# A change to a kernel

A Trainium2 kernel in Tile for eight cores. Each change is traced through the code before it is run; then its result is given, and at the end why.

## The inputs

From the reference program:

~~~python
D_MODEL = 1024
BATCH = 1
SEQ = 256
DEPTH = 2
GRID_W = 64
CTX_LEN = 256
N_EVEN = (DEPTH + 1) // 2
N_ODD = DEPTH // 2
EPS = 1e-6
ROPE_BASE = 10000.0
CHUNK = 128
Q_BLOCK = 128
RET_HEADS = 8
RET_DK = 64
RET_DV = 64
RET_WIDTH = RET_HEADS * RET_DV
SSD_HEADS = 8
SSD_HEADDIM = 64
SSD_INNER = SSD_HEADS * SSD_HEADDIM
SSD_GROUPS = 2
SSD_STATE = 128
SSD_CONV = 5
CONV_CH = SSD_INNER + 2 * SSD_GROUPS * SSD_STATE
IN0_SPLITS = [RET_WIDTH, 2 * RET_WIDTH, 3 * RET_WIDTH, 4 * RET_WIDTH, 4 * RET_WIDTH + SSD_INNER, 4 * RET_WIDTH + SSD_INNER + CONV_CH]
IN0_WIDTH = 4 * RET_WIDTH + SSD_INNER + CONV_CH + 2 * SSD_HEADS
MIX0_WIDTH = RET_WIDTH + SSD_INNER
MLA_HEADS = 16
QK_NOPE = 64
QK_ROPE = 32
V_HEAD = 64
KV_RANK = 256
Q_RANK = 768
IN1_WIDTH = Q_RANK + KV_RANK + QK_ROPE
MLA_WIDTH = MLA_HEADS * V_HEAD
_FF_CEIL = -(-8 * D_MODEL // 3)
D_FF = -(-_FF_CEIL // 256) * 256
kernel_name = 'hybrid_retention_ssd_mla_prefix_dit'
~~~

## The kernel

This version passes the check below. Parts that the changes do not touch are left out, as marked.

~~~python
import numpy as np
import ml_dtypes
import concourse.bass as bass
from concourse import mybir
from contextlib import ExitStack
ALL = ("core_a", "core_b", "hbm")
GROUPS = [list(range(8))]
A = mybir.ActivationFunctionType
O = mybir.AluOpType
X = mybir.AxisListType.X
BF = mybir.dt.bfloat16
HF = mybir.dt.float16
F32 = mybir.dt.float32
EPS = 1e-6
SM = 96.0**-0.5
LNEXP = "natural_log_exp_and_others"
SILU = "silu_and_others"
RSQRT = "abs_reciprocal_sqrt_and_small"
TAGS = {
    "wo0": "W16", "wmo": "W16", "wmi": "WMI", "oall2": "WMI",
    "wg0": "WG", "wg1": "WG", "wu0": "WU", "wu1": "WU",
    "wa1": "E1", "ag0c": "E1", "ag1": "E1",
    "wa2": "E2", "ag0l": "E2", "part1": "E2",
    "aT": "E0", "part0c": "E0", "red1": "E0",
    "labc": "L4", "red0c": "L4",
    "wa0": "A4", "part0l": "A4",
    "red0l": "diag",
    "ofin": "xo", "hid0c": "H", "hid1": "H", "rcvQ": "L4x", "mAg": "L4x", "wkp": "A4",
    "pexp0": "wB", "pexp1": "wC", "pexp2": "wqk", "pexp3": "wsw",
    "pT0": "Dm", "pT1": "e2", "pT2": "mret", "pT3": "mrx",
    "wqn": "M", "wqp": "PR", "osend": "PSx", "oall": "PRx",
    "kn": "sgz", "vv": "conv2", "qn": "raw0", "qp": "raw1",
# ... lines 33 to 50 left out
def rope_angles(rot_dim):
    t = np.arange(256)
    n = rot_dim // 4
    inv = 10000.0 ** (-np.arange(n, dtype=np.float32) / n)
    ang = np.concatenate([(t // 64)[:, None] * inv, (t % 64)[:, None] * inv], -1).astype(np.float32)
    return np.cos(ang).T, np.sin(ang).T
def f16_consts():
    t = np.arange(128)[:, None]
    i = np.arange(128)[None, :]
    masks = np.zeros((128, 128))
    masks[64:, 64:] = 1.0 / 512
    return np.concatenate([np.eye(128), np.full((128, 128), 1.0 / 1024), i >= t, i <= t, masks], 1).astype(np.float16)
# ... lines 63 to 77 left out
def kernel(tc, ins, outs):
# ... lines 79 to 84 left out
    with ExitStack() as es:
# ... lines 86 to 90 left out
        ET = mybir.EngineType
        es.enter_context(tc.manual_schedule(engines={ET.Activation, ET.SP, ET.Pool, ET.PE, ET.DVE}))
        def ps(shape, dt=F32, name="p"):
            return pp.tile(shape, dt, tag="ps", name=name)
        class _SB:
            def tile(self, shape, dt, name):
                return sbp.tile(shape, dt, name=name, tag=TAGS.get(name, name))
        sb = _SB()
        V, S, G = nc.vector, nc.scalar, nc.gpsimd
        mm = nc.tensor.matmul
        act = S.activation
        sync_dep = mybir.DependencyInfo(mybir.DependencyClass.Sync, mybir.DependencyReason.DATA)
        def gate(inst, *on):
            for o in on:
                tc.add_manual_dep(inst.ins, o.ins.name, sync_dep)
        def dma(out, in_, eng=None):
            return (eng or nc.sync).dma_start(out=out, in_=in_)
        def load(shape, dt, src, name, eng=None):
            t = sb.tile(shape, dt, name=name)
            dma(t[:], src, eng)
            return t
        class Exchanges:
            def __init__(self, outs_, n):
                self.stack = es.enter_context(ExitStack())
                self.cc = self.stack.enter_context(tc.collective(replica_groups=GROUPS, shared_outs=[o[:] for o in outs_], sems=n))
                self.free = iter(self.cc.sems)
            def send(self, out, in_, **pattern):
                sem = next(self.free)
                return sem, self.cc.remote_dma_broadcast_einops(out, in_, remote_sem=sem, **pattern), out
            def gather(self, out, in_):
                return self.send(out, in_, repeat="R p f -> S p R f")
            def scatter(self, out, in_):
                return self.send(out, in_, rearrange="R p S f -> S p R f")
            def receive(self, sent):
                for sem, inc, out in sent:
                    self.cc.wait_inc(sem, inc, acquire=[out])
            def close(self):
                self.stack.close()
        def warm(n):
            p = ps([128, 512], name="pwarm")
            for i in range(n):
                mm(p[:], ident, wrm[:], start=True, stop=True)
        xo = sb.tile([64, 1024], BF, name="xo")
        dma(xo[0:32, :], ins["ctx"][0])
        nc.scalar.preload_act_table_set(LNEXP)
        dma(xo[32:64, :], ins["x"][0], S)
        cond = sb.tile([128, 2], BF, name="cond")
        dma(cond[:, 0:1], ins["c_ctx"][:].rearrange("(p o) -> p o", o=1), G)
        dma(cond[:, 1:2], ins["c"][0].rearrange("(p o) -> p o", o=1), G)
        idt = load([128, 128], HF, cb_d[:, 0:128], "idt")
        ident = idt[:]
        wa0 = load([128, 2048], BF, ins["w_ada"][0][:, 0:2048], "wa0")
        brow = sb.tile([48, 2, 128], BF, name="brow")
        dma(brow[:], ins["b_ada"][:, :].rearrange("l (t p) -> t l p", p=128), S)
        par = sb.tile([128, 8], BF, name="par")
        for i, nm in enumerate(("ret_decay_logit", "ssd_dt_bias", "ssd_a_log")):
            dma(par[:, 2 * i : 2 * i + 2], ins[nm][0].rearrange("d h -> h d").to_broadcast([128, 2]), G)
        dma(par[:, 6:7], ins["ssd_d"][:].to_broadcast([128, 1]), G)
        pid = nc.sync.partition_id()
        grp = pid // 4
        win = ins["ret_ssd_w_in"][0].rearrange("(k p) n -> p k n", p=128)
        wdt = load([128, 8, 16], BF, win[:, :, 3584:3600], "wdt")
        oneh = load([128, 8], BF, oneh_d[bass.ds(pid, 1), :].to_broadcast([128, 8]), "oneh")
        wtm = sb.tile([128, 8, 194], BF, name="wtm")
        load_tm = lambda i: dma(wtm[:, :, 64 * i : 64 * i + 64], win[:, :, bass.ds(pid * 64 + 1024 + 512 * i, 64)])
        load_tm(0)
        load_tm(1)
        load_tm(2)
        c_one = sb.tile([128, 1], F32, name="c_one")
        G.memset(c_one[:], 1.0)
        c_l8 = sb.tile([128, 1], F32, name="c_l8")
        G.memset(c_l8[:], float(np.log(0.125)))
        epst = sb.tile([128, 3], F32, name="epst")
        for i, e_ in enumerate((EPS, EPS / 4, EPS * 0.75)):
            G.memset(epst[:, i : i + 1], e_)
        c_eps, c_eps4, c_eps34 = (epst[:, i : i + 1] for i in range(3))
        epsS = sb.tile([128, 1], F32, name="epsS")
        G.memset(epsS[0:64, :], 1.0)
        G.memset(epsS[64:128, :], EPS)
        Dm = sb.tile([128, 2, 256], F32, name="Dm")
        G.iota(Dm[:], [[-128, 2], [1, 256]], 0, -1, allow_small_or_imprecise_dtypes=True)
        raw = []
        for c in range(3):
            r_ = sb.tile([128, 2, 260], HF, name=f"raw{c}")
# ... lines 175 to 177 left out
        onesF = sb.tile([128, 128], HF, name="onesF")
        G.memset(onesF[:], 1.0)
        wrm = sb.tile([128, 512], HF, name="wrm")
        G.memset(wrm[:], 0.0)
        sc = sb.tile([128, 2], F32, name="sc")
        scb = sb.tile([128, 2], HF, name="scb")
        def ada(pa, t0, w, ntile, w0=0):
            for t in range(ntile):
                mm(pa[:, t0 + t, :], w[:, 128 * (w0 + t) : 128 * (w0 + t) + 128], scb[:], start=True, stop=True)
        def rms_bcast(sq_list, T, eps, name, dt=F32):
            p = ps([128, T], name="prms")
            for i, s_ in enumerate(sq_list):
                mm(p[:], ones, s_, start=i == 0, stop=i == len(sq_list) - 1)
            r = sb.tile([128, T], dt, name=name)
            act(r[:], p[:], A.Abs_reciprocal_sqrt, bias=eps)
            return r
        ss = sb.tile([64, 2], F32, name="ss")
        sqj = sb.tile([64, 1024], BF, name="sqj")
        act(sqj[:, 0:512], xo[:, 0:512], A.Square, accum_out=ss[:, 0:1])
        V.tensor_tensor_reduce(sqj[:, 512:1024], xo[:, 512:1024], xo[:, 512:1024], 1.0 / 1024, EPS, O.mult, O.add, ss[:, 1:2])
        rt = sb.tile([64, 1], F32, name="rt")
        act(rt[:], ss[:, 0:1], A.Ln, scale=1.0 / 1024, bias=ss[:, 1:2])
        act(rt[:], rt[:], A.Exp, scale=-0.5)
        act(sc[:], cond[:], A.Exp, scale=-1.0)
        xn = sb.tile([64, 1024], HF, name="xn")
        xsnd = sb.tile([128, 8, 64], HF, name="xsnd")
        for hf in range(2):
            V.tensor_scalar(xn[:, 512 * hf : 512 * hf + 512], xo[:, 512 * hf : 512 * hf + 512], rt[:], None, O.mult)
        pxs = []
        for hf in range(2):
            pxs.append(ps([128, 4, 64], HF, name="pxs"))
            for d in range(4):
                nc.tensor.transpose(pxs[hf][:, d, :], xn[:, 512 * hf + 128 * d : 512 * hf + 128 * d + 128], ident[0:64, 0:64])
        V.tensor_scalar(sc[:], sc[:], 1.0, None, O.add)
        V.reciprocal(sc[:], sc[:])
        V.tensor_tensor(scb[:], sc[:], cond[:], O.mult)
        V.tensor_copy(xsnd[:, 0:4, :], pxs[0][:])
        pA = ps([128, 16, 2], name="padaA")
        ada(pA, 0, wa0, 16)
        act(xsnd[:, 4:8, :], pxs[1][:], A.Copy)
        mA = sb.tile([128, 16, 2], F32, name="mA")
        V.tensor_copy(mA[:], pA[:])
        idb = sb.tile([64, 64], BF, name="idb")
        V.tensor_copy(idb[:], ident[0:64, 0:64])
        pbr = ps([128, 96], BF, name="pbr")
        for l in range(2):
            nc.tensor.transpose(pbr[:, 48 * l : 48 * l + 48], brow[:, l, :], idb[0:48, 0:48])
        pxo = ps([128, 8, 64], BF, name="pxo")
        for d in range(8):
            nc.tensor.transpose(pxo[:, d, :], xo[:, 128 * d : 128 * d + 128], idb[:])
        hT = sb.tile([128, 8, 64], F32, name="hT")
        hT_i = act(hT[:], pxo[:], A.Copy)
        warm(8)
        bT = sb.tile([128, 96], F32, name="bT")
        V.tensor_copy(bT[:], pbr[:])
        V.tensor_scalar(bT[:, 8:16], bT[:, 8:16], 1.0, None, O.add)
        mAg = sb.tile([128, 8, 32], F32, name="mAg")
        aT = sb.tile([128, 8, 512], HF, name="aT")
# ... lines 236 to 244 left out
        wqk = sb.tile([128, 8, 128], BF, name="wqk")
        gate(dma(wqk[:, :, 0:64], win[:, :, bass.ds(pid * 64, 64)]), hT_i)
        dma(wqk[:, :, 64:128], win[:, :, bass.ds(pid * 64 + 512, 64)])
        cwr = sb.tile([6, 384], BF, name="cwr")
# ... lines 249 to 263 left out
        wnv = sb.tile([128, 8], BF, name="wnv")
        dma(wnv[0:64, :], ins["ret_gn_w"][0].rearrange("(r p) -> p r", p=64))
        dma(wnv[64:128, :], ins["ssd_norm_w"][0].rearrange("(r p) -> p r", p=64))
        wo0 = sb.tile([128, 8, 1024], BF, name="wo0")
# ... lines 268 to 270 left out
        def load_cols(nm, l, g=None):
            w = sb.tile([128, 8, 352], BF, name=f"w{nm[0]}{l}")
            i = dma(w[:], ins[f"w_ffn_{nm}"][l].rearrange("(k p) n -> p k n", p=128))
            if g is not None:
                gate(i, g)
            return w
        def load_down(l, g=None):
            wd = sb.tile([128, 3, 1024], BF, name=f"wd{l}")
            i = dma(wd[:, 0:2, :], ins["w_ffn_down"][l][0:256, :].rearrange("(k p) n -> p k n", p=128))
            if g is not None:
                gate(i, g)
            dma(wd[0:96, 2, :], ins["w_ffn_down"][l][256:352, :])
            return wd
        parf = sb.tile([128, 8], F32, name="parf")
        V.tensor_copy(parf[:, 0:7], par[:, 0:7])
        lg = sb.tile([128, 2], F32, name="lg")
        t1 = sb.tile([128, 2], F32, name="t1")
# ... lines 288 to 290 left out
        nega = sb.tile([128, 2], F32, name="nega")
        act(nega[:], parf[:, 4:6], A.Exp)
        V.scalar_tensor_tensor(lg[:], parf[:, 0:2], 0.0, t1[:], O.min, O.subtract)
        nlgb = sb.tile([128, 1], F32, name="nlgb")
# ... lines 295 to 297 left out
        mret = sb.tile([128, 512], F32, name="mret")
        mrx = sb.tile([128, 512], F32, name="mrx")
        e1 = sb.tile([128, 512], F32, name="e1")
        e2 = sb.tile([128, 512], F32, name="e2")
        xb = sb.tile([128, 2], F32, name="xb")
# ... lines 303 to 305 left out
        tdt = sb.tile([128, 16, 8], F32, name="tdt")
        V.tensor_tensor(tdt[:], wdt[:].rearrange("p k (d h) -> p (k d) h", h=8), oneh[:].unsqueeze(1).to_broadcast([128, 16, 8]), O.mult)
        wdo = sb.tile([128, 8, 2], F32, name="wdo")
        V.tensor_reduce(wdo[:].rearrange("p k d -> p (k d)"), tdt[:], X, O.add)
        V.tensor_copy(wtm[:, :, 192:194], wdo[:])
        m0a = sb.tile([128, 16, 2], F32, name="m0a")
# ... lines 312 to 322 left out
        diagD = sb.tile([128, 128], HF, name="diagD")
# ... lines 324 to 327 left out
        wsw = sb.tile([128, 8, 4, 32], BF, name="wsw")
# ... lines 329 to 332 left out
        gz = sb.tile([128, 4, 128], HF, name="gz")
        vtm = sb.tile([128, 4, 64], HF, name="vtm")
        pdt = sb.tile([128, 4, 2], F32, name="pdt")
# ... lines 336 to 347 left out
        cwf = sb.tile([128, 3, 6], F32, name="cwf")
        V.tensor_copy(cwf[:], pcw[:])
        dt_ = sb.tile([128, 4, 2], F32, name="dt_")
        ax = sb.tile([128, 4, 2], F32, name="ax")
# ... lines 352 to 361 left out
        qT = sb.tile([64, 512], HF, name="qT")
        kT = sb.tile([64, 512], HF, name="kT")
        act(qT[:, 0:256], pqk[0:64, 0:256], A.Copy)
        act(kT[:, 0:256], pqk[64:128, 0:256], A.Copy)
        ra = sb.tile([128, 256], HF, name="ra")
        rb = sb.tile([128, 256], HF, name="rb")
        V.tensor_tensor(ra[:], pqk[:, 256:512], cosR, O.mult)
        V.tensor_tensor(rb[:], psw[:], sinR, O.mult)
        la = sb.tile([128, 4, 2], F32, name="la")
        V.tensor_tensor(la[:], dt_[:], nega[:].unsqueeze(1).to_broadcast([128, 4, 2]), O.mult)
        lah = sb.tile([128, 8], HF, name="lah")
        V.tensor_copy(lah[:], la[:].rearrange("p t d -> p (t d)"))
        labc = sb.tile([128, 8, 128], HF, name="labc")
# ... lines 375 to 378 left out
        ddt = sb.tile([128, 4], F32, name="ddt")
        V.tensor_tensor(ddt[:], dt_[:, :, 0], dt_[:, :, 1], O.subtract)
        diag = sb.tile([128, 3, 5, 128], HF, name="diag")
        for c in (1, 2, 0):
            G.tensor_tensor(diag[:, c], ident.unsqueeze(1).to_broadcast([128, 5, 128]), cwf[:, c, 0:5].unsqueeze(2).to_broadcast([128, 5, 128]), O.mult)
        wsel = sb.tile([128, 4, 128], HF, name="wsel")
        for t in range(4):
            G.tensor_scalar(wsel[:, t, :], triu, ddt[:, t : t + 1], dt_[:, t, 1:2], O.mult, O.add)
        def inproj_cm(c, w):
            pr = ps([128, 256 if c == 0 else 512], name="praw")
            if c == 0:
                for s in range(2):
                    for k in range(8):
                        mm(pr[64 * s : 64 * s + 64, :], w[:, k, :], aT[:, k, 256 * s : 256 * s + 256], start=k == 0, stop=k == 7)
            else:
                for k in range(8):
                    mm(pr[:], w[:, k, :], aT[:, k, :], start=k == 0, stop=k == 7)
            return pr
        def conv_mm(c):
            pc = ps([128, 256 if c == 0 else 512], name="pconv")
            for j in range(5):
                mm(pc[:], diag[:, c, j, :], raw[c][:, 0, j : j + 256] if c == 0 else raw[c][:, :, j : j + 256], start=j == 0, stop=j == 4)
            return pc
        def scores(kt_ap, qt_ap, t0, s):
            p = ps([128, 2, 256], name="psc")
            for a in range(2):
                mm(p[:, a, :], kt_ap[:, 128 * (t0 + a) : 128 * (t0 + a) + 128], qt_ap[:, 256 * s : 256 * s + 256], start=True, stop=True)
            return p
# ... lines 407 to 422 left out
        cc_ = sb.tile([128, 4, 2], F32, name="cc_")
        V.tensor_copy(cc_[:], pcc[:])
        ncc = sb.tile([128, 4, 2], F32, name="ncc")
        V.tensor_scalar(ncc[:], pcc[:], -1.0, None, O.mult)
        ecc = sb.tile([128, 2, 2], F32, name="ecc")
        act(ecc[:], cc_[:, 2:4, :], A.Exp)
        tot = sb.tile([128, 2], F32, name="tot")
        V.tensor_copy(tot[:, 0:1], Rf[:, 0, 255:256])
        V.tensor_copy(tot[:, 1:2], Rb[:, 0, 0:1])
        wx = sb.tile([128, 2, 2], F32, name="wx")
# ... lines 433 to 435 left out
        M = sb.tile([128, 4, 256], HF, name="M")
        eb = sb.tile([128, 4, 128], F32, name="eb")
        def blk(R_, t, bb):
            return R_[:, t // 2, 128 * bb : 128 * bb + 128]
        def decay_bias(t):
            act(eb[:, t], blk(Rb, t, t % 2), A.Identity, bias=ncc[:, t, 1:2])
        def decay_off(t):
            o_ = 1 - t % 2
            d = 0 if o_ > t % 2 else 1
            mo = M[:, t, 128 * o_ : 128 * o_ + 128]
            act(mo, blk((Rf, Rb)[d], t, o_), A.Exp, bias=ncc[:, t, d : d + 1])
            G.tensor_scalar(mo, mo, dt_[:, t, d : d + 1], None, O.mult)
        def decay_min(t):
            V.scalar_tensor_tensor(eb[:, t], blk(Rf, t, t % 2), cc_[:, t, 0:1], eb[:, t], O.subtract, O.min)
        def decay_diag():
            act(eb[:], eb[:], A.Exp)
            for t in range(4):
                b = t % 2
                G.tensor_tensor(M[:, t, 128 * b : 128 * b + 128], eb[:, t], wsel[:, t], O.mult)
        mret3 = mret[:].rearrange("p (a i) -> p a i", a=2)
        mrx3 = mrx[:].rearrange("p (a i) -> p a i", a=2)
        PS = sb.tile([128, 4, 256], HF, name="PS")
        PSx = sb.tile([128, 2, 256], HF, name="PSx")
        PR = sb.tile([128, 4, 256], HF, name="PR")
        PRx = sb.tile([128, 2, 256], HF, name="PRx")
# ... lines 461 to 473 left out
        py = ps([128, 4, 64], name="pyr")
# ... lines 475 to 482 left out
        mv = sb.tile([128, 4, 2], F32, name="mv")
        st = sb.tile([128, 4, 6], F32, name="st")
# ... lines 485 to 488 left out
        grs = sb.tile([128, 4], F32, name="grs")
# ... lines 490 to 492 left out
        BT, CT = (sb.tile([128, 512], HF, name=f"conv{c}") for c in (1, 2))
# ... lines 494 to 498 left out
        yf = sb.tile([128, 4, 64], F32, name="yf")
# ... lines 500 to 502 left out
        sgz = sb.tile([128, 4, 128], HF, name="sgz")
# ... lines 504 to 506 left out
        xsT = sb.tile([128, 256], HF, name="xsT")
        act(xsT[:], pc0[:], A.Silu, bias=cwf[:, 0, 5:6])
        act(PSx[:], pS[0][:], A.Copy)
        V.tensor_tensor(PS[:, 2:4, :], pS[1][:], M[:, 2:4, :], O.mult)
        V.tensor_tensor(PS[:, 0:2, :], pS[2][:], M[:, 0:2, :], O.mult)
        ycat = sb.tile([128, 4, 128], HF, name="ycat")
# ... lines 513 to 516 left out
        for a in range(2):
            nc.tensor.transpose(pxt[:, a].rearrange("p s c -> p (s c)"), xsT[:, 128 * a : 128 * a + 128], ident)
        xtm = sb.tile([128, 4, 64], HF, name="xtm")
        V.tensor_copy(xtm[:].rearrange("p (s a) c -> p a s c", s=2), pxt[:])
        xw = sb.tile([128, 2, 2, 64], HF, name="xw")
        V.tensor_tensor(xw[:], xtm[:, 0:2, :].unsqueeze(2).to_broadcast([128, 2, 2, 64]), wx[:].unsqueeze(3).to_broadcast([128, 2, 2, 64]), O.mult)
        ada(pB, 16, wa1, 16, 16)
        mB = sb.tile([128, 160], F32, name="mB")
        act(mB[:, 0:64], pB[:, 0:32].rearrange("p a b -> p (a b)"), A.Copy)
        nc.scalar.preload_act_table_set(RSQRT)
        mBg = sb.tile([128, 1280], F32, name="mBg")
        mBs = [mBg[:, 0:512].rearrange("p (r f) -> p r f", r=8), mBg[:, 512:1280].rearrange("p (r f) -> p r f", r=8)]
        yall = sb.tile([128, 8, 64], HF, name="yall")
        ysend = sb.tile([128, 8, 64], HF, name="ysend")
# ... lines 531 to 543 left out
        z2 = sb.tile([128, 2, 64], F32, name="z2")
        V.tensor_tensor(z2[:], px[:, :, 0, :], ecc[:, :, 0].unsqueeze(2).to_broadcast([128, 2, 64]), O.mult)
        for b in range(2):
            V.scalar_tensor_tensor(z2[:, b, :], px[:, b, 1, :], ecc[:, b, 1:2], z2[:, b, :], O.mult, O.add)
        V.tensor_tensor(z2[:], z2[:], pz[:, 2:4, :], O.add)
        V.tensor_tensor(ycat[:, 0:2, 64:128], pz[:, 0:2, :], sgz[:, 0:2, 64:128], O.mult)
        V.tensor_tensor(ycat[:, 2:4, 64:128], z2[:], sgz[:, 2:4, 64:128], O.mult)
# ... lines 551 to 553 left out
        for h in range(2):
            pyts.append(ps([128, 2, 128], HF, name="pyt"))
            for t in range(2):
                nc.tensor.transpose(pyts[h][:, t, :], ycat[:, 2 * h + t, :], ident)
        V.tensor_copy(ysend[:, :, 0:32], pyts[0][:].rearrange("p t (r i) -> p (t r) i", i=32))
        ys_i = act(ysend[:, :, 32:64], pyts[1][:].rearrange("p t (r i) -> p (t r) i", i=32), A.Copy)
        act(mB[:, 64:160], pB2[:].rearrange("p a b -> p (a b)"), A.Copy)
        i1 = cc.remote_dma_broadcast_einops(yall[:], ysend[:], remote_sem=cc.sems[1], rearrange="R p S f -> S p R f")
        i2 = cc.remote_dma_broadcast_einops(mBs[1], mB[:, 64:160], remote_sem=cc.sems[2], repeat="R p f -> S p R f")
# ... lines 563 to 568 left out
        ag0 = [sb.tile([128, p, 8, 256 // p], HF, name=n) for p, n in ((1, "ag0c"), (2, "ag0l"))]
        red0 = [sb.tile([128, 2048], HF, name=f"red0{n}") for n in "cl"]
        rcv = [sb.tile([128, 3, 8, 32], HF, name=f"rcv{c}") for c in range(2)]
        rcvQ = sb.tile([128, 8, 192], HF, name="rcvQ")
        oall = sb.tile([128, 8, 32], HF, name="oall")
        xch = Exchanges(ag0 + red0 + rcv + [rcvQ, oall], 13)
        mall = sb.tile([128, 80, 2], F32, name="mall")
        m0 = mall[:, 0:32, :]
        m1 = mall[:, 32:80, :]
        def ada_sum(lo, hi):
            V.tensor_reduce(mall[:, lo:hi, :].rearrange("p a b -> p (a b)"), mBs[lo > 0].rearrange("p r f -> p f r"), X, O.add)
            V.tensor_tensor(mall[:, lo:hi, :], mall[:, lo:hi, :], bT[:, 16 + lo : 16 + hi].unsqueeze(2).to_broadcast([128, hi - lo, 2]), O.add)
        ada_sum(0, 32)
        def bcm(m, lo, c, n=8):
            return m[:, lo : lo + n, c : c + 1].to_broadcast([128, n, 32])
        def expand(m, lo, c, name):
            t = sb.tile([128, 8, 32], HF, name=name)
            G.tensor_copy(t[:], bcm(m, lo, c))
            return t
        sh_f0 = [expand(m0, 8, c, f"sh_f0{c}") for c in range(2)]
        sqy = sb.tile([128, 512], BF, name="sqy")
        yallf = yall[:].rearrange("p r i -> p (r i)")
        sqy_i = V.tensor_tensor(sqy[:], yallf, yallf, O.mult)
        pq = ps([128, 64], name="pq")
        for r in range(8):
            mm(pq[:], maskS, sqy[:, 64 * r : 64 * r + 64], start=r == 0, stop=r == 7)
        warm(3)
        rsy = sb.tile([128, 64], HF, name="rsy")
        act(rsy[:], pq[:], A.Abs_reciprocal_sqrt, bias=epsS[:])
        yw = sb.tile([128, 8, 64], HF, name="yw")
        V.tensor_tensor(yw[:], yall[:], wnv[:].unsqueeze(2).to_broadcast([128, 8, 64]), O.mult)
        yn = sb.tile([128, 8, 64], HF, name="yn")
        V.tensor_tensor(yn[:], yw[:], rsy[:].unsqueeze(1).to_broadcast([128, 8, 64]), O.mult)
        PIECES = ((0, 4), (4, 2), (6, 2))
        def proj_res(w, rhs, c, m, gate_lo, sc_lo, name):
            h = hT[:, :, 32 * c : 32 * c + 32]
            sq = sb.tile([128, 8, 32], BF, name=f"sq_{name}")
            hs = sb.tile([128, 8, 32], HF, name=f"hs_{name}")
            for hf in range(2):
                po = ps([128, 4, 32], name="po")
                for d in range(4):
                    dd = 4 * hf + d
                    for r in range(8):
                        mm(po[:, d, :], w[:, r, 128 * dd : 128 * dd + 128], rhs(r), start=r == 0, stop=r == 7)
                d4 = slice(4 * hf, 4 * hf + 4)
                gp = wk.tile([128, 4, 32], F32, name="gp", tag="gp")
                V.tensor_tensor(gp[:], po[:], bcm(m, gate_lo + 4 * hf, c, 4), O.mult)
                V.tensor_tensor(h[:, d4], gp[:], h[:, d4], O.add)
                i = act(sq[:, d4], h[:, d4], A.Square)
                i0 = i if hf == 0 else i0
            V.tensor_tensor(hs[:], h, bcm(m, sc_lo, c), O.mult)
            return (sq, hs), i0
        def norm_a(src, c, m, sc_lo, name):
            sq = sb.tile([128, 8, 32], BF, name=f"sq_{name}")
            hs = sb.tile([128, 8, 32], HF, name=f"hs_{name}")
            for hf in range(2):
                d4 = slice(4 * hf, 4 * hf + 4)
                act(sq[:, d4], src[hf][:], A.Square)
                V.tensor_tensor(hs[:, d4], src[hf][:], bcm(m, sc_lo + 4 * hf, c, 4), O.mult)
            return sq, hs
        def norm_r(sq, name):
            return rms_bcast([sq[:, d, :] for d in range(8)], 32, c_eps, f"r_{name}", HF)
        def norm_b(sq, hs, sh, name, r=None):
            r = r or norm_r(sq, name)
            a = sb.tile([128, 8, 32], HF, name=f"a_{name}")
            for hf in range(2):
                d4 = slice(4 * hf, 4 * hf + 4)
                V.tensor_tensor(hs[:, d4], hs[:, d4], r[:].unsqueeze(1).to_broadcast([128, 4, 32]), O.mult)
            for hf in range(2):
                d4 = slice(4 * hf, 4 * hf + 4)
                i_ = V.tensor_tensor(a[:, d4], hs[:, d4], sh[:, d4], O.add)
            return a, i_
        def ffn_gather(xch, a, ag):
            pieces = ag.shape[1]
            n = 8 // pieces
            xch.receive([xch.gather(ag[:, q], a[:, n * q : n * q + n, :].rearrange("p d i -> p (d i)")) for q in range(pieces)])
            return lambda k: ag[:, k // n].rearrange("p r (d i) -> p r d i", d=n)[:, :, k % n, :]
        def pieces_of(t):
            return [t[:, 256 * lo : 256 * (lo + n)].rearrange("p (s f) -> p s f", s=8) for lo, n in PIECES]
        nn = lambda c: 128 if c < 2 else 96
        def ffn_up(weights, agk, name, split):
            wg, wu = weights[:2]
            hid = sb.tile([128, 3, 256], HF, name=name)
            hi = []
            for c in range(3):
                n = nn(c)
                pg = ps([128, 256], name="pg")
                pu = ps([128, 256], name="pu")
                for ks in (range(4), range(4, 8)) if split and c == 0 else (range(8),):
                    for p_, w_ in ((pg, wg), (pu, wu)):
                        for k in ks:
                            mm(p_[0:n, :], w_[:, k, 128 * c : 128 * c + n], agk(k), start=k == 0, stop=k == 7)
                sg = wk.tile([128, 256], F32, name="sg", tag="sg")
                act(sg[0:n, :], pg[0:n, :], A.Silu)
                i = V.tensor_tensor(hid[0:n, c, :], pu[0:n, :], sg[0:n, :], O.mult)
                hi.append(i)
            return hid, hi
        def ffn_down(weights, hid, c_, m, gate_lo, name):
            wd = weights[2]
            part = sb.tile([128, 2048], HF, name=name)
            pv = pieces_of(part)
            order = []
            for lo, n in PIECES:
                order += [(d, c) for d in range(lo, lo + n) for c in (0, 1)]
                order += [(d, 2) for d in range(lo, lo + n)]
            pds = {}
            for d, c in order:
                if c == 0:
                    pds[d] = ps([128, 256], name="pd")
                n = nn(c)
                mm(pds[d][:], wd[0:n, c, 128 * d : 128 * d + 128], hid[0:n, c, :], start=c == 0, stop=c == 2)
                if c == 2:
                    q = [i for i, (lo, _) in enumerate(PIECES) if lo <= d][-1]
                    o_ = pv[q].rearrange("p s (d i) -> p s d i", i=32)[:, :, d - PIECES[q][0], :]
                    i_ = pds[d][:].rearrange("p (s i) -> p s i", s=8)
                    g = m[:, gate_lo + d, c_ : c_ + 1]
                    if d % 2 == 0:
                        act(o_, i_, A.Copy, scale=g)
                    else:
                        last = V.tensor_scalar(o_, i_, g, None, O.mult)
            return part, last
        def ffn_scatter(xch, part, red):
            pv, rv = pieces_of(part), pieces_of(red)
            xch.receive([xch.scatter(rv[q], pv[q]) for q in range(len(PIECES))])
            return rv
        hi = sb.tile([128, 8, 64], HF, name="hi")
        lo_ = sb.tile([128, 8, 64], BF, name="lo_")
        def split(c, eng):
            c32 = slice(32 * c, 32 * c + 32)
            eng.tensor_copy(hi[:, :, c32], hT[:, :, c32])
            eng.tensor_tensor(lo_[:, :, c32], hT[:, :, c32], hi[:, :, c32], O.subtract)
        def residual(c):
            pr = [ps([128, 4, 32], name="pred") for _ in range(2)]
            for hf in range(2):
                for n, part in enumerate((hi, lo_)):
                    mm(pr[hf][:], ident, part[:, 4 * hf : 4 * hf + 4, 32 * c : 32 * c + 32], start=n == 0, stop=False)
            return pr
        def reduce_in(pr, red, qs=(0, 1, 2)):
            for q in qs:
                lo, n = PIECES[q]
                for r in range(8):
                    mm(pr[lo // 4][:, lo % 4 : lo % 4 + n, :].rearrange("p d i -> p (d i)"), ident, red[q][:, r, :], start=False, stop=lo + n in (4, 8) and r == 7)
        n_l, nl_i = proj_res(wo0, lambda r: yn[:, r, 32:64], 1, m0, 0, 16, "f0l")
        split(1, G)
        a_l, _ = norm_b(*n_l, sh_f0[1], "f0l")
        ag_l = ffn_gather(xch, a_l, ag0[1])
        n_c, nc_i = proj_res(wo0, lambda r: yn[:, r, 0:32], 0, m0, 0, 16, "f0c")
        wd0 = load_down(0, nc_i)
        ffn0 = (wg0, wu0, wd0)
        a_c, _ = norm_b(*n_c, sh_f0[0], "f0c")
        ag_c = ffn_gather(xch, a_c, ag0[0])
        split(0, G)
        ada_sum(32, 80)
        sh_mla = [expand(m1, 0, c, f"sh_mla{c}") for c in range(2)]
        sh_f1 = expand(m1, 24, 1, "sh_f1")
        nc.scalar.preload_act_table_set(SILU)
        hid_l, hl = ffn_up(ffn0, ag_l, "hid0l", True)
        qnw = sb.tile([128, 6], BF, name="qnw")
        gate(dma(qnw[:], ins["mla_q_norm_w"][0].rearrange("(k p) -> p k", p=128)), hl[0])
        kvw = load([128, 2], BF, ins["mla_kv_norm_w"][0].rearrange("(k p) -> p k", p=128), "kvw")
        wukv = load([128, 2, 256], BF, ins["mla_w_ukv"][0].rearrange("(k p) n -> p k n", p=128), "wukv")
        wuq = load([128, 6, 192], BF, ins["mla_w_uq"][0].rearrange("(k p) n -> p k n", p=128), "wuq")
        wmi = sb.tile([128, 8, 1056], BF, name="wmi")
        wmiv = ins["mla_w_in"][0].rearrange("(k p) n -> p k n", p=128)
        dma(wmi[:, 0:3], wmiv[:, 0:3])
        part_l, pl_i = ffn_down(ffn0, hid_l, 1, m0, 24, "part0l")
        nc.scalar.preload_act_table_set(LNEXP)
        red_l = ffn_scatter(xch, part_l, red0[1])
        qnf = sb.tile([128, 6], F32, name="qnf")
        G.tensor_scalar(qnf[:], qnw[:], 0.75 ** 0.5, None, O.mult)
        kvf = sb.tile([128, 2], F32, name="kvf")
        G.tensor_scalar(kvf[:], kvw[:], 0.5, None, O.mult)
        wk4 = wukv[:].rearrange("p k (h s c) -> p k s h c", h=2, s=2)
        wkn = sb.tile([128, 2, 2, 128], HF, name="wkn")
        for s in range(2):
            G.tensor_tensor(wkn[:, :, s, :].rearrange("p k (h c) -> p k h c", h=2), wk4[:, :, s], kvf[:].unsqueeze(2).unsqueeze(3).to_broadcast([128, 2, 2, 64]), O.mult)
        wuq4 = wuq[:].rearrange("p k (h c) -> p k h c", h=2)
        qb = qnf[:].unsqueeze(2).unsqueeze(3)
        wqn = sb.tile([128, 6, 2, 64], HF, name="wqn")
        G.tensor_tensor(wqn[:], wuq4[:, :, :, 0:64], qb.to_broadcast([128, 6, 2, 64]), O.mult)
        wqp = sb.tile([128, 6, 2, 2, 32], HF, name="wqp")
        G.tensor_tensor(wqp[:, :, :, 0], wuq4[:, :, :, 64:96], qb.to_broadcast([128, 6, 2, 32]), O.mult)
        G.tensor_tensor(wqp[:, :, :, 1, 0:16], wuq4[:, :, :, 80:96], qb.to_broadcast([128, 6, 2, 16]), O.mult)
        G.tensor_tensor(wqp[:, :, :, 1, 16:32], wuq4[:, :, :, 64:80], qb.to_broadcast([128, 6, 2, 16]), O.mult)
        hid_c = sb.tile([128, 3, 256], HF, name="hid0c")
        def up_mm(w, c):
            p = ps([128, 256], name="pgu")
            for k in range(8):
                mm(p[0 : nn(c), :], w[:, k, 128 * c : 128 * c + nn(c)], ag_c(k), start=k == 0, stop=k == 7)
            return p
        def sigmoid(c, pg):
            sg = wk.tile([128, 256], F32, name="sg", tag="sg")
            s_ = sg[0 : nn(c), :]
            act(s_, pg[0 : nn(c), :], A.Exp, scale=-1.0)
            act(s_, s_, A.Ln, bias=c_one[0 : nn(c)])
            act(s_, s_, A.Exp, scale=-1.0)
            return s_
        def swiglu(c, pg, pu, s_):
            V.tensor_tensor(s_, pg[0 : nn(c), :], s_, O.mult)
            return V.tensor_tensor(hid_c[0 : nn(c), c, :], pu[0 : nn(c), :], s_, O.mult)
        hc = []
        for c in range(2):
            pg, pu = up_mm(ffn0[0], c), up_mm(ffn0[1], c)
            hc.append(swiglu(c, pg, pu, sigmoid(c, pg)))
        gate(dma(wmi[:, 3:8], wmiv[:, 3:8]), pl_i)
        fnw = load([128, 8], BF, ins["final_norm_w"][:].rearrange("(k p) -> p k", p=128), "fnw")
        ro = sb.tile([128, 2, 32], F32, name="ro")
        dma(ro[:].rearrange("p a i -> p (a i)"), ro_d[bass.ds(pid, 1)].rearrange("o p f -> (o p) f"))
        wmo = sb.tile([128, 8, 1024], BF, name="wmo")
        wmov = ins["mla_w_out"][0].rearrange("(k p) n -> p k n", p=128)
        dma(wmo[:, 0:5], wmov[:, 0:5])
        pg = up_mm(ffn0[0], 2)
        s_2 = sigmoid(2, pg)
        pr_l = residual(1)
        reduce_in(pr_l, red_l)
        sq_l, hs_l = norm_a(pr_l, 1, m1, 8, "mlal")
        for hf in range(2):
            act(hT[:, 4 * hf : 4 * hf + 4, 32:64], pr_l[hf][:], A.Copy)
        nc.scalar.preload_act_table_set(RSQRT)
        pu = up_mm(ffn0[1], 2)
        swiglu(2, pg, pu, s_2)
        a_ml, _ = norm_b(sq_l, hs_l, sh_mla[1], "mlal")
        part_c, pc_i = ffn_down(ffn0, hid_c, 0, m0, 24, "part0c")
        wkp = sb.tile([128, 8, 2, 4, 32], BF, name="wkp")
        pe_ = lambda lo, n: wmi[:, :, lo : lo + n].unsqueeze(2).to_broadcast([128, 8, 4, n])
        G.tensor_copy(wkp[:, :, 0], pe_(1024, 32))
        G.tensor_copy(wkp[:, :, 1, :, 0:16], pe_(1040, 16))
        G.tensor_copy(wkp[:, :, 1, :, 16:32], pe_(1024, 16))
        red_c = ffn_scatter(xch, part_c, red0[0])
        def mla_cols(p, t0, a):
            for t in range(p.shape[1]):
                for k in range(8):
                    mm(p[:, t, :], wmi[:, k, 128 * (t0 + t) : 128 * (t0 + t) + 128], a[:, k, :], start=k == 0, stop=k == 7)
        def mla_kv(a):
            p = ps([128, 2, 32], name="pckv")
            mla_cols(p, 6, a)
            return p
        def mla_pe(a, n):
            p = ps([128, 2, 32], name="pkpe")
            for j in range(n):
                for k in range(8):
                    mm(p[:, j, :], wkp[:, k, j].rearrange("p a b -> p (a b)"), a[:, k, :], start=k == 0, stop=k == 7)
            return p
        def latent_sq(ps_, name):
            sq = sb.tile([128, 6, 32], BF, name=f"sqm{name}")
            t = 0
            for p in ps_:
                act(sq[:, t : t + p.shape[1]], p[:], A.Square)
                t += p.shape[1]
            return [sq[:, i, :] for i in range(t)]
        def latent_ms(sqs):
            pk = ps([128, 32], name="pmr")
            for i, sq in enumerate(sqs):
                mm(pk[:], ones, sq, start=i == 0, stop=i == len(sqs) - 1)
            return pk
        def latent_r(pk, eps, name):
            rr = sb.tile([128, 32], F32, name=f"rrm{name}")
            act(rr[:], pk[:], A.Abs_reciprocal_sqrt, bias=eps)
            return rr
        def latent_scale(out, p, rr):
            n = p.shape[1]
            return V.tensor_tensor(out.rearrange("p (c i) -> p c i", c=n), p[:], rr[:].unsqueeze(1).to_broadcast([128, n, 32]), O.mult)
        qn = sb.tile([128, 256], HF, name="qn")
        qp = sb.tile([128, 256], HF, name="qp")
        kn = sb.tile([128, 512], HF, name="kn")
        vv = sb.tile([128, 4, 128], HF, name="vv")
        snds = [sb.tile([128, 96], HF, name=f"snd{c}") for c in range(2)]
        sndq = sb.tile([128, 192], HF, name="sndq")
        pcq = [ps([128, 3, 32], name="pcq") for _ in range(2)]
        for h in range(2):
            mla_cols(pcq[h], 3 * h, a_ml)
        p_l = mla_kv(a_ml)
        pr_c = residual(0)
        sqq = latent_sq(pcq, "q")
# ... lines 843 to 848 left out
        reduce_in(pr_c, red_c, (2,))
        pe_l = mla_pe(a_ml, 2)
        sq_c, hs_c = norm_a(pr_c, 0, m1, 8, "mlac")
        a_mc, _ = norm_b(sq_c, hs_c, sh_mla[0], "mlac")
        rr_l = latent_r(pkl, c_eps4, "l")
        latent_scale(snds[1][:, 0:64], p_l, rr_l)
        kr = sb.tile([128, 2, 32], F32, name="kr")
        V.tensor_tensor(kr[:], pe_l[:], ro[:], O.mult)
        sl_i = V.tensor_tensor(snds[1][:, 64:96], kr[:, 0, :], kr[:, 1, :], O.add)
        xch.receive([xch.gather(rcvQ[:], sndq[:]), xch.send(rcv[1][:], snds[1][:].rearrange("p (c i) -> p c i", c=3), repeat="R p c i -> S p c R i")])
        p_c = mla_kv(a_mc)
        pe_c = mla_pe(a_mc, 1)
# ... lines 861 to 868 left out
        def keys(c):
            pkn = ps([128, 256], name="pkn")
            for k in range(2):
                mm(pkn[:], wkn[:, k, 0, :], rcv[c][:, k, :, :].rearrange('p r i -> p (r i)'), start=k == 0, stop=k == 1)
            act(kn[:, 256 * c : 256 * c + 256], pkn[:], A.Copy)
        def values(c):
            pv = ps([128, 2, 128], name="pv")
            for t in range(2):
                for k in range(2):
                    mm(pv[:, t, :], rcv[c][:, k, 4 * t : 4 * t + 4, :].rearrange('p r i -> p (r i)'), wkn[:, k, 1, :], start=k == 0, stop=k == 1)
            return pv
        V.tensor_copy(snds[0][:, 64:96], pe_c[:, 0, :])
        sc_i = latent_scale(snds[0][:, 0:64], p_c, rr_c)
        xch.receive([xch.send(rcv[0][:], snds[0][:].rearrange("p (c i) -> p c i", c=3), repeat="R p c i -> S p c R i")])
        gate(dma(wmo[:, 5:8], wmov[:, 5:8]), sc_i)
        wg1 = load_cols("gate", 1)
        wu1 = load_cols("up", 1)
# ... lines 886 to 894 left out
        osend = sb.tile([128, 8, 32], HF, name="osend")
        mnl = sb.tile([128, 4], F32, name="mnl")
        mn = sb.tile([128, 4], F32, name="mn")
        se = sb.tile([128, 4], F32, name="se")
        units = [(qt, h) for qt in range(2) for h in range(2)]
        pscs = []
        def score_pe(u, c):
            qt, h = units[u]
            hs_ = slice(64 * h, 64 * h + 64)
            mm(pscs[u][:, 256 * c : 256 * c + 256], qp[hs_, 128 * qt : 128 * qt + 128], rcv[c][hs_, 2].rearrange("p r i -> p (r i)"), start=True, stop=False)
        def score_nope(u, c):
            qt, h = units[u]
            hs_ = slice(64 * h, 64 * h + 64)
            mm(pscs[u][:, 256 * c : 256 * c + 256], qn[hs_, 128 * qt : 128 * qt + 128], kn[hs_, 256 * c : 256 * c + 256], start=False, stop=True)
        for u in range(4):
            pscs.append(ps([128, 512], name="patt"))
            score_pe(u, 1)
        for u in range(4):
            score_nope(u, 1)
        for u in range(4):
            V.tensor_reduce(mnl[:, u : u + 1], pscs[u][:, 256:512], X, O.min)
        keys(0)
        for u in range(4):
            score_pe(u, 0)
            if u % 2 == 1:
                score_nope(u - 1, 0)
                score_nope(u, 0)
        pvs[0] = values(0)
        act(vv[:, 2:4, :], pvs[1][:], A.Copy)
        pes = []
        for u in range(4):
            pe = sb.tile([128, 512], HF, name=f"pexp{u}")
            V.tensor_tensor_reduce(pe[:, 0:256], pscs[u][:, 0:256], wrm[:, 0:256], 1.0, mnl[:, u : u + 1], O.add, O.min, mn[:, u : u + 1])
            act(pe[:], pscs[u][:], A.Exp, scale=-1.0, bias=mn[:, u : u + 1], accum_out=se[:, u : u + 1])
            pes.append(pe)
        V.tensor_copy(vv[:, 0:2, :], pvs[0][:])
        on = sb.tile([128, 2, 128], HF, name="on")
        ptrs = [ps([128, 4, 128], HF, name="ptr") for u in range(2)]
        pos = [ps([128, 2, 64], name="pot") for qt in range(2)]
        pons = [ps([128, 128], HF, name="pon")]
        ptrs += [ps([128, 4, 128], HF, name="ptr") for u in range(2)]
        pons += [ps([128, 128], HF, name="pon")]
        pTs = []
        def flip(u):
            ptr = ptrs[u]
            for kt in range(4):
                nc.tensor.transpose(ptr[:, kt, :], pes[u][:, 128 * kt : 128 * kt + 128], ident)
            pT = sb.tile([128, 4, 128], HF, name=f"pT{u}")
            if u == 3:
                act(pT[:], ptr[:], A.Copy)
            else:
                V.tensor_copy(pT[:], ptr[:])
            pTs.append(pT)
        def weigh(u):
            qt, h = units[u]
            for kt in range(4):
                mm(pos[qt][:, h, :], pTs[u][:, kt, :], vv[:, kt, 64 * h : 64 * h + 64], start=kt == 0, stop=kt == 3)
        def divide(qt):
            V.tensor_tensor(on[:, qt].rearrange("p (h c) -> p h c", h=2), pos[qt][:], se[:, 2 * qt : 2 * qt + 2].unsqueeze(2).to_broadcast([128, 2, 64]), O.mult)
        def close(qt):
            pon = pons[qt]
            nc.tensor.transpose(pon[:], on[:, qt], ident)
            return act(osend[:, 4 * qt : 4 * qt + 4, :], pon[:].rearrange("p (s i) -> p s i", s=4), A.Copy)
        flip(0)
        flip(1)
        weigh(0)
        flip(2)
        weigh(1)
        V.reciprocal(se[:], se[:])
        flip(3)
        weigh(2)
        divide(0)
        weigh(3)
        close(0)
        divide(1)
        os_i = close(1)
        nc.scalar.preload_act_table_set(RSQRT)
        wd1 = load_down(1, os_i)
        xch.receive([xch.scatter(oall[:], osend[:])])
        xch.close()
        ag1 = sb.tile([128, 2, 8, 128], HF, name="ag1")
        red1 = sb.tile([128, 2048], HF, name="red1")
        oall2 = sb.tile([32, 2, 8, 512], BF, name="oall2")
        xch = Exchanges([ag1, red1, oall2], 7)
        n_1, _ = proj_res(wmo, lambda r: oall[:, r, :], 1, m1, 16, 32, "f1")
        split(1, G)
        a_1, a1_i = norm_b(*n_1, sh_f1, "f1")
        ag_1 = ffn_gather(xch, a_1, ag1)
        gate(nc.scalar.preload_act_table_set(SILU), a1_i)
        warm(8)
        hid_1, _ = ffn_up((wg1, wu1), ag_1, "hid1", True)
        ffn1 = (wg1, wu1, wd1)
        part_1, _ = ffn_down(ffn1, hid_1, 1, m1, 40, "part1")
        nc.scalar.preload_act_table_set(RSQRT)
        red_1 = ffn_scatter(xch, part_1, red1)
        pr_1 = residual(1)
        reduce_in(pr_1, red_1)
        sqf = sb.tile([128, 8, 32], BF, name="sqf")
        hw = sb.tile([128, 8, 32], HF, name="hw")
        for hf in range(2):
            d4 = slice(4 * hf, 4 * hf + 4)
            act(sqf[:, d4], pr_1[hf][:], A.Square)
            V.tensor_tensor(hw[:, d4], pr_1[hf][:], fnw[:, d4].unsqueeze(2).to_broadcast([128, 4, 32]), O.mult)
        prf = ps([32, 1], name="prf")
        for d in range(8):
            mm(prf[:], sqf[:, d, :], ones[:, 0:1], start=d == 0, stop=d == 7)
        rf = sb.tile([32, 1], F32, name="rf")
        act(rf[:], prf[:], A.Abs_reciprocal_sqrt, bias=c_eps[0:32])
        ofin = sb.tile([32, 2, 512], BF, name="ofin")
        for hf in range(2):
            pf = ps([32, 4, 128], HF, name="pf")
            for d in range(4):
                nc.tensor.transpose(pf[:, d, :], hw[:, 4 * hf + d, :], ident)
            o_ = ofin[:, hf, :]
            if hf == 0:
                V.tensor_scalar(o_, pf[:].rearrange("p a b -> p (a b)"), rf[:], None, O.mult)
            else:
                act(o_, pf[:].rearrange("p a b -> p (a b)"), A.Copy, scale=rf[:])
        xch.receive([xch.gather(oall2[:, q], ofin[:, q]) for q in range(2)])
        xch.close()
        for q in range(2):
            nc.sync.dma_start(out=outs[0][0].rearrange("(r p) n -> p r n", p=32)[:, :, 512 * q : 512 * q + 512], in_=oall2[:, q])
~~~

## The check

Each version is built for the chip and then run in the instruction-level simulator with its race detector on. The run must end, and the outputs must be finite and agree with the reference within bounds. A version can fail by a data race, a semaphore race, a deadlock, NaN or inf, wrong values, a read of memory that it has not written, or a refusal by the build. The simulator fills memory that was never written with NaN and refuses most reads of bytes that still belong to an earlier tile. Tile gives a tile its slot at its first write; tiles of one tag take their slots in the order in which the code first writes them, while other ready work may be reordered; a deadlock over slots is found when the kernel is built. The race detector takes semaphore waits and drains, with what follows from them, as order. Queue order serves between TensorE's matmuls and transposes, except in the row-tile case below; on another engine it does not order a compute instruction's write after an earlier compute instruction's read, whatever the distance. It also counts as data races, when nothing orders them, two engines on one PSUM bank and 32-partition quadrant, reads included; two matmuls from different row tiles of one tiling mode into one bank and quadrant; and two Pool instructions in which different Q7 cores both read or both write the same 16 partitions, the cores being counted from each operand's start partition. A wait on an engine's compute instruction covers its earlier compute instructions. Most reads of SBUF or PSUM bytes last written under another tensor's name are refused, padding included.

## Change 1, to the kernel above

~~~diff
--- before.py
+++ after.py
@@ -17,7 +17,7 @@
 SILU = "silu_and_others"
 RSQRT = "abs_reciprocal_sqrt_and_small"
 TAGS = {
-    "wo0": "W16", "wmo": "W16", "wmi": "WMI", "oall2": "WMI",
+    "wo0": "W16", "wmo": "W16", "wmi": "WMI", "oall22560": "WG", "oall23841": "WMI", "oall23842": "A4",
     "wg0": "WG", "wg1": "WG", "wu0": "WU", "wu1": "WU",
     "wa1": "E1", "ag0c": "E1", "ag1": "E1",
     "wa2": "E2", "ag0l": "E2", "part1": "E2",
@@ -710,12 +710,15 @@
                     mm(pr[lo // 4][:, lo % 4 : lo % 4 + n, :].rearrange("p d i -> p (d i)"), ident, red[q][:, r, :], start=False, stop=lo + n in (4, 8) and r == 7)
         n_l, nl_i = proj_res(wo0, lambda r: yn[:, r, 32:64], 1, m0, 0, 16, "f0l")
         split(1, G)
+        warm(3)
         a_l, _ = norm_b(*n_l, sh_f0[1], "f0l")
         ag_l = ffn_gather(xch, a_l, ag0[1])
         n_c, nc_i = proj_res(wo0, lambda r: yn[:, r, 0:32], 0, m0, 0, 16, "f0c")
         wd0 = load_down(0, nc_i)
         ffn0 = (wg0, wu0, wd0)
+        warm(2)
         a_c, _ = norm_b(*n_c, sh_f0[0], "f0c")
+        warm(4)
         ag_c = ffn_gather(xch, a_c, ag0[0])
         split(0, G)
         ada_sum(32, 80)
@@ -787,13 +790,16 @@
         nc.scalar.preload_act_table_set(RSQRT)
         pu = up_mm(ffn0[1], 2)
         swiglu(2, pg, pu, s_2)
-        a_ml, _ = norm_b(sq_l, hs_l, sh_mla[1], "mlal")
-        part_c, pc_i = ffn_down(ffn0, hid_c, 0, m0, 24, "part0c")
         wkp = sb.tile([128, 8, 2, 4, 32], BF, name="wkp")
         pe_ = lambda lo, n: wmi[:, :, lo : lo + n].unsqueeze(2).to_broadcast([128, 8, 4, n])
         G.tensor_copy(wkp[:, :, 0], pe_(1024, 32))
         G.tensor_copy(wkp[:, :, 1, :, 0:16], pe_(1040, 16))
         G.tensor_copy(wkp[:, :, 1, :, 16:32], pe_(1024, 16))
+        r_l = norm_r(sq_l, "mlal")
+        a_ml = sb.tile([128, 8, 32], HF, name="a_mlal")
+        G.tensor_tensor(hs_l[:], hs_l[:], r_l[:].unsqueeze(1).to_broadcast([128, 8, 32]), O.mult)
+        G.tensor_tensor(a_ml[:], hs_l[:], sh_mla[1][:], O.add)
+        part_c, pc_i = ffn_down(ffn0, hid_c, 0, m0, 24, "part0c")
         red_c = ffn_scatter(xch, part_c, red0[0])
         def mla_cols(p, t0, a):
             for t in range(p.shape[1]):
@@ -911,8 +917,9 @@
             score_pe(u, 1)
         for u in range(4):
             score_nope(u, 1)
-        for u in range(4):
-            V.tensor_reduce(mnl[:, u : u + 1], pscs[u][:, 256:512], X, O.min)
+        low = lambda u: V.tensor_reduce(mnl[:, u : u + 1], pscs[u][:, 256:512], X, O.min)
+        for u in range(3):
+            low(u)
         keys(0)
         for u in range(4):
             score_pe(u, 0)
@@ -926,6 +933,8 @@
             pe = sb.tile([128, 512], HF, name=f"pexp{u}")
             V.tensor_tensor_reduce(pe[:, 0:256], pscs[u][:, 0:256], wrm[:, 0:256], 1.0, mnl[:, u : u + 1], O.add, O.min, mn[:, u : u + 1])
             act(pe[:], pscs[u][:], A.Exp, scale=-1.0, bias=mn[:, u : u + 1], accum_out=se[:, u : u + 1])
+            if u == 0:
+                low(3)
             pes.append(pe)
         V.tensor_copy(vv[:, 0:2, :], pvs[0][:])
         on = sb.tile([128, 2, 128], HF, name="on")
@@ -940,10 +949,7 @@
             for kt in range(4):
                 nc.tensor.transpose(ptr[:, kt, :], pes[u][:, 128 * kt : 128 * kt + 128], ident)
             pT = sb.tile([128, 4, 128], HF, name=f"pT{u}")
-            if u == 3:
-                act(pT[:], ptr[:], A.Copy)
-            else:
-                V.tensor_copy(pT[:], ptr[:])
+            V.tensor_copy(pT[:], ptr[:])
             pTs.append(pT)
         def weigh(u):
             qt, h = units[u]
@@ -970,18 +976,19 @@
         os_i = close(1)
         nc.scalar.preload_act_table_set(RSQRT)
         wd1 = load_down(1, os_i)
+        warm(8)
         xch.receive([xch.scatter(oall[:], osend[:])])
         xch.close()
         ag1 = sb.tile([128, 2, 8, 128], HF, name="ag1")
         red1 = sb.tile([128, 2048], HF, name="red1")
-        oall2 = sb.tile([32, 2, 8, 512], BF, name="oall2")
-        xch = Exchanges([ag1, red1, oall2], 7)
+        oall2 = [sb.tile([32, 8, n], BF, name=f"oall2{n}{q}") for q, n in enumerate((256, 384, 384))]
+        xch = Exchanges([ag1, red1] + oall2, 8)
         n_1, _ = proj_res(wmo, lambda r: oall[:, r, :], 1, m1, 16, 32, "f1")
         split(1, G)
         a_1, a1_i = norm_b(*n_1, sh_f1, "f1")
         ag_1 = ffn_gather(xch, a_1, ag1)
         gate(nc.scalar.preload_act_table_set(SILU), a1_i)
-        warm(8)
+        warm(12)
         hid_1, _ = ffn_up((wg1, wu1), ag_1, "hid1", True)
         ffn1 = (wg1, wu1, wd1)
         part_1, _ = ffn_down(ffn1, hid_1, 1, m1, 40, "part1")
@@ -1000,17 +1007,16 @@
             mm(prf[:], sqf[:, d, :], ones[:, 0:1], start=d == 0, stop=d == 7)
         rf = sb.tile([32, 1], F32, name="rf")
         act(rf[:], prf[:], A.Abs_reciprocal_sqrt, bias=c_eps[0:32])
-        ofin = sb.tile([32, 2, 512], BF, name="ofin")
-        for hf in range(2):
-            pf = ps([32, 4, 128], HF, name="pf")
-            for d in range(4):
-                nc.tensor.transpose(pf[:, d, :], hw[:, 4 * hf + d, :], ident)
-            o_ = ofin[:, hf, :]
-            if hf == 0:
-                V.tensor_scalar(o_, pf[:].rearrange("p a b -> p (a b)"), rf[:], None, O.mult)
-            else:
-                act(o_, pf[:].rearrange("p a b -> p (a b)"), A.Copy, scale=rf[:])
-        xch.receive([xch.gather(oall2[:, q], ofin[:, q]) for q in range(2)])
+        ofin = sb.tile([32, 1024], BF, name="ofin")
+        pfs = [ps([32, 512], HF, name="pf") for _ in range(2)]
+        for d in range(8):
+            nc.tensor.transpose(pfs[d // 4][:, 128 * (d % 4) : 128 * (d % 4) + 128], hw[:, d, :], ident)
+        V.tensor_scalar(ofin[:, 0:256], pfs[0][:, 0:256], rf[:], None, O.mult)
+        act(ofin[:, 512:768], pfs[1][:, 0:256], A.Copy, scale=rf[:])
+        V.tensor_scalar(ofin[:, 256:512], pfs[0][:, 256:512], rf[:], None, O.mult)
+        V.tensor_scalar(ofin[:, 768:1024], pfs[1][:, 256:512], rf[:], None, O.mult)
+        OUT = ((0, 256), (256, 384), (640, 384))
+        xch.receive([xch.gather(oall2[q][:], ofin[:, lo : lo + n]) for q, (lo, n) in enumerate(OUT)])
         xch.close()
-        for q in range(2):
-            nc.sync.dma_start(out=outs[0][0].rearrange("(r p) n -> p r n", p=32)[:, :, 512 * q : 512 * q + 512], in_=oall2[:, q])
+        for q, (lo, n) in enumerate(OUT):
+            nc.sync.dma_start(out=outs[0][0].rearrange("(r p) n -> p r n", p=32)[:, :, lo : lo + n], in_=oall2[q][:])
~~~

### Trace

1. Hunks in order.
   - TAGS: `oall2` leaves "WMI". `oall22560` goes to "WG", `oall23841` to "WMI", `oall23842` to "A4".
   - `warm(3)`, `warm(2)`, `warm(4)` around the ffn0 norms: tag "ps".
   - `wkp` copies move before `a_ml`. The scaling and shift of `a_ml` move to Pool (`hs_l`, `r_l`, `sh_mla[1]`), and `ffn_down` part0c comes after.
   - `low(u)`: the minimum of unit 3 is taken after unit 0's Exp (`mnl`, `pscs[3]`).
   - `pT3` is copied by VectorE instead of ScalarE.
   - `warm(8)` before the `oall` scatter.
   - `oall2` becomes three tiles [32, 8, 256 or 384]; `Exchanges` gets five outs and 8 semaphores.
   - `warm(8)` becomes `warm(12)` before the last `ffn_up`.
   - `ofin` becomes [32, 1024], with two `pf` tiles, four copies, three gathers and three stores.

2. Names and sizes. `f"oall2{n}{q}"` with (0,256), (1,384), (2,384) gives `oall22560`, `oall23841`, `oall23842`, which match TAGS.
   - WG: `wg1` is 8·352·2 = 5632 B and the new tile 8·256·2 = 4096 B, so it fits.
   - WMI: `wmi` is 8·1056·2 = 16896 B against 6144 B.
   - A4: `wa0` is 4096 B, `part0l` 4096 B, `wkp` 8·2·4·32·2 = 4096 B. The new 6144 B grows the tag by 2048 B per partition.

   The total cannot be formed from the printed lines, and 2 KiB is small growth.

3. Semaphores of the second exchange. `ffn_gather` on `ag1` takes 2, `ffn_scatter` 3 pieces, and the last gather 3: 2+3+3 = 8, matching `Exchanges([ag1, red1] + oall2, 8)`. The first exchange is untouched: 1+2 gathers, 3+3 scatters, then `rcvQ`, `rcv[1]`, `rcv[0]`, `oall` make 13. The counts agree.

4. Added warm matmuls. Each writes `p[:]`, [128, 512] F32 = 2048 B, exactly one bank, with `start=True, stop=True`, from `ident` and `wrm`, both written early. Nobody reads the bank. Consecutive ones write the same bank on TensorE from the same full row tile; matmuls start and complete in program order, as the Trainium skill's TensorE page says. `warm(4)` and `warm(8)` precede receives, and need no later instruction. Nothing found here.

5. The `a_ml` move. Do the Pool operands break a rule? `r_l` comes from `rms_bcast(..., HF)`, an SBUF tile [128, 32]; `hs_l` and `sh_mla[1]` are SBUF [128, 8, 32] HF. No PSUM operand reaches GpSimd. The first product writes `hs_l` in place, and the second reads it on the same partitions, so each Q7 core sees its own 16. Tile adds the semaphores. `a_ml` is allocated once as `a_mlal`, fully written (8·32 columns), and `mla_cols` reads it afterwards.

6. Does the `wkp` move make a cycle? On Pool, `wkp` now waits for the `wmi[:, 3:8]` load and the end of the reads of `part0l`. `gate(dma(wmi[:, 3:8], wmiv[:, 3:8]), pl_i)` depends on the ffn_down of part l, already traced. The sends of `part0l` are traced earlier too, and their results were used by `reduce_in(pr_l, red_l)`. Nothing there needs `part_c`. The order is acyclic.

7. `low(3)`. Trips: `low(0)`, `low(1)`, `low(2)` before `keys(0)`; at u=0 the TTR uses `mnl[:, 0:1]`, then `low(3)` writes `mnl[:, 3:4]`; at u=3 the TTR reads it. Written before read. Is `pscs[3][:, 256:512]` still intact? `score_pe(3, 0)` has `start=True` into columns 0:256 of the same bank. By the skill's PSUM page this clears bits, not data, and the c=1 group was already stopped. At that time ScalarE reads `pscs[0]`, another bank, and TensorE's writes to `pscs[3]` precede in trace order, so Tile inserts the wait. `pT3` on VectorE reads PSUM once and writes all 512 columns: legal.

8. The tail. `pfs[0]` takes d=0..3, `pfs[1]` d=4..7, each transpose [128, 32] into [32, 128] HF, 128 columns, even and 4-byte aligned. `ofin` is written at 0:256, 512:768, 256:512, 768:1024: all 1024 columns. `OUT` ends 256, 640, 1024, with no gap. ScalarE and VectorE both read `pfs[1]`, 0:256 then 256:512 of one bank; Tile tracks bank overlap and serializes that pair. Each gather maps [32, n] to [32, 8, n], and the stores use the same ranges. Values come out right.

9. Slots of the exchange outs. Peers write these buffers, so a core must own the slot before it tells peers that it is ready. The outs are handed over on entry: `tc.collective(replica_groups=GROUPS, shared_outs=[o[:] for o in outs_], sems=n)`. When is each slot's earlier holder finished?
   - `ag1` in E1: `ag0c` was last read by `up_mm`, long before.
   - `red1` in E0: `part0c` was sent before.
   - `oall23841` in WMI: `wmi` was last read by the mla products and the `wkp` copies.
   - `oall23842` in A4: `wkp` was last read by `mla_pe(a_mc, 1)`.
   - `oall22560` in WG: the holder is `wg1`, written by `load_cols("gate", 1)` before attention. Its last reader is `hid_1, _ = ffn_up((wg1, wu1), ag_1, "hid1", True)`, which stands after the entry.

10. Does that close into a cycle? `ffn_up` reads `agk(k)` from `ag1`, which arrives through `ag_1 = ffn_gather(xch, a_1, ag1)`, a send inside this same exchange. If the entry claims every shared out, the chain is: entry waits for the release of `wg1`; the release waits for 3 column chunks × 8 matmuls on `wg1`; those wait for the `ag1` receive; that receive waits for sends admitted only after the entry. Every core holds the same chain. With one WG slot no reordering helps, since `wg1` is written before `oall22560` in that tag.

11. Two things could open it: a second buffer in WG, or a claim made only at the gather of that tile. The pool line is left out. The printed structure speaks for a claim at entry. The kernel closes the first exchange and opens a second exactly where `ag1`, `red1` and the old `oall2` have their slots free; every out of the second exchange before the change had a finished holder. `acquire=[out]` in `wait_inc` hands a buffer back after arrival, so the buffer was given away earlier. The Trainium skill does not say when a shared out is claimed.

12. Weighing. Arithmetic, semaphores, operands and the PSUM order close. The one new dependency that does not close is `oall22560` over `wg1`, whose readers lie inside the exchange that lists it. If it bites, it does so on every schedule and is met while building, before any race or value could show. The forecast is a slot deadlock.

Verdict before the run: it deadlocks (chance of passing: 21 in 100).

### Result

The version deadlocked.

~~~text
concourse.bass_interp.DeadlockException: Deadlock detected!
Tile oall22560_1707 (needed by I-1710, InstRemoteDMABroadcastHostgenTriggerAnt from kernel.py::115) is waiting for a slot of tag 'WG' of pool 'sb' (bufs=1); all of that tag's slots are held by wg1_1557.
If the tiles on a line above must be live at the same time, raise bufs= for their tag or give some of them another tag.
Core 0, ins I-1711, InstRegisterAlu from kernel.py::115 deadlocked waiting for instruction I-1710, InstRemoteDMABroadcastHostgenTriggerAnt from kernel.py::115 to start in instruction I-1711
Core 0, ins I-1789, InstTensorCopy from kernel.py::698 deadlocked waiting for instruction I-1711, InstRegisterAlu from kernel.py::115 to start in instruction I-1789
Core 0, ins I-1790, InstTensorTensor from kernel.py::699 deadlocked waiting for instruction I-1789, InstTensorCopy from kernel.py::698 to complete in instruction I-1790
Core 0, ins I-1807, InstRemoteDMABroadcastHostgenTriggerAnt from kernel.py::119 deadlocked waiting for instruction I-1710, InstRemoteDMABroadcastHostgenTriggerAnt from kernel.py::115 to complete in instruction I-1807
Core 0, ins I-1807, InstRemoteDMABroadcastHostgenTriggerAnt from kernel.py::119 deadlocked waiting for instruction I-1790, InstTensorTensor from kernel.py::699 to start in instruction I-1807
Core 0, ins I-1807, InstRemoteDMABroadcastHostgenTriggerAnt from kernel.py::119 deadlocked waiting for instruction I-1711, InstRegisterAlu from kernel.py::115 to start in instruction I-1807
Core 0, ins I-1808, InstRemoteDMABroadcastHostgenTriggerAnt from kernel.py::119 deadlocked waiting for instruction I-1807, InstRemoteDMABroadcastHostgenTriggerAnt from kernel.py::119 to start in instruction I-1808
Core 0, ins I-1809, InstRemoteWaitInc from kernel.py::126 deadlocked waiting for instruction I-18
~~~

## Trying a fix

Steps 9 and 10 found it: `oall22560_1707`, needed by I-1710, waits for the single `WG` slot that `wg1_1557` holds. I-1789 and I-1790 are `split(1, G)` stuck behind entry, I-1807 the gather. The message is cut at I-18. The repair must give every out a slot free at entry.

~~~diff
--- before.py
+++ after.py
@@ -18,5 +18,5 @@
 RSQRT = "abs_reciprocal_sqrt_and_small"
 TAGS = {
-    "wo0": "W16", "wmo": "W16", "wmi": "WMI", "oall22560": "WG", "oall23841": "WMI", "oall23842": "A4",
+    "wo0": "W16", "wmo": "W16", "wmi": "WMI", "oall2": "WMI",
     "wg0": "WG", "wg1": "WG", "wu0": "WU", "wu1": "WU",
     "wa1": "E1", "ag0c": "E1", "ag1": "E1",
@@ -982,6 +982,8 @@
         ag1 = sb.tile([128, 2, 8, 128], HF, name="ag1")
         red1 = sb.tile([128, 2048], HF, name="red1")
-        oall2 = [sb.tile([32, 8, n], BF, name=f"oall2{n}{q}") for q, n in enumerate((256, 384, 384))]
-        xch = Exchanges([ag1, red1] + oall2, 8)
+        OUT = ((0, 256), (256, 384), (640, 384))
+        oall2 = sb.tile([32, 8192], BF, name="oall2")
+        oview = [oall2[:, 8 * lo : 8 * (lo + n)].rearrange("p (r f) -> p r f", r=8) for lo, n in OUT]
+        xch = Exchanges([ag1, red1, oall2], 8)
         n_1, _ = proj_res(wmo, lambda r: oall[:, r, :], 1, m1, 16, 32, "f1")
         split(1, G)
@@ -1016,7 +1018,6 @@
         V.tensor_scalar(ofin[:, 256:512], pfs[0][:, 256:512], rf[:], None, O.mult)
         V.tensor_scalar(ofin[:, 768:1024], pfs[1][:, 256:512], rf[:], None, O.mult)
-        OUT = ((0, 256), (256, 384), (640, 384))
-        xch.receive([xch.gather(oall2[q][:], ofin[:, lo : lo + n]) for q, (lo, n) in enumerate(OUT)])
+        xch.receive([xch.gather(oview[q], ofin[:, lo : lo + n]) for q, (lo, n) in enumerate(OUT)])
         xch.close()
         for q, (lo, n) in enumerate(OUT):
-            nc.sync.dma_start(out=outs[0][0].rearrange("(r p) n -> p r n", p=32)[:, :, lo : lo + n], in_=oall2[q][:])
+            nc.sync.dma_start(out=outs[0][0].rearrange("(r p) n -> p r n", p=32)[:, :, lo : lo + n], in_=oview[q])
~~~

The three pieces become disjoint runs of one tile in `WMI`: 4096 + 6144 + 6144 = 16384 B, inside the 16896 B of `wmi`, whose readers all precede the entry. `A4` no longer grows, and eight semaphores still match 2 + 3 + 3. Flat slices viewed in three dimensions already serve as destinations in `pieces_of`. What remains is a second fault hidden in the Pool move, the warm matmuls or the tail; the trace and a recount show none. Chance of passing: 89 in 100.

The patched version passed the check.

The run confirms that the patched version passes the whole check, though it was not run on a chip. The patch cures the fault: the shared outs no longer include a tile that needs the slot of `wg1`, and no wait is added. It gives up only the three separate output tiles; the three gathers and three stores stay. The Pool move, the warm matmuls and the tail passed only together, so none is proven alone.

## Why change 1 failed

The rule comes from the message: a shared out that was not written before takes its slot at the collective's entry, so in a tag with `bufs=1` the earlier holder must be finished without anything that arrives inside that exchange or is queued behind its entry. Before the change `"oall2": "WMI"` ensured this, since the readers of `wmi` stand before the entry.

On a chip. The build stops while the instructions are being ordered, so no program exists and nothing reaches a chip.

On a chip. The build stops while the instructions are being ordered, so no program exists and nothing reaches a chip.

The trace in hindsight. The forecast was right. Steps 9 and 10 decided it, and both hold: the last readers of `wg1` stand after the entry and need `ag1`, which arrives only through sends inside that exchange.

One argument in step 11 is unsound. `acquire=[out]` makes this core's later reads and writes of the buffer wait for the count, and says nothing here about when the slot is claimed. The conclusion, a claim at entry, is right because the message shows it, and `bufs=1` rules out the second buffer that the left-out pool line might have given.

The patched version keeps the other edits that the trace closed in steps 4 to 8, and passed with them.

To carry over. When a change moves an output buffer of a collective into another pool tag, find the tag's present holder and its last reader. If that reader stands after the collective's entry and needs data received inside it, or work that is queued behind the entry as `split(1, G)` is here, a one-slot tag deadlocks.
